# Input projection front end: the RMS-norm, scale, transpose and split of the token tiles turned into a tile-by-tile pipeline

A Trainium2 kernel in raw Bass, reviewed for correctness before it was run.

## The reference

~~~python
import math
import jax
import jax.numpy as jnp
from jax import lax
import numpy as np
D_MODEL = 1024
BATCH = 1
SEQ = 1024
DEPTH = 1
DEC_BATCH = 1
DEC_SEQ = 32
PAST_LEN = 512
CHUNK = 64
EPS = 1e-6
NEG_INF = -1e30
Q_BLOCK = 128
A_HEADS = 8
A_DK = 64
A_DV = 2 * A_DK
S_INNER = 2 * D_MODEL
S_HEAD_P = 64
S_HEADS = S_INNER // S_HEAD_P
S_GROUPS = 4
S_HPG = S_HEADS // S_GROUPS
S_STATE = 128
S_CONV = 4
S_CONV_DIM = S_INNER + 2 * S_GROUPS * S_STATE
P_HEADS = 8
P_NKEYS = 128
P_EXPERTS = P_NKEYS * P_NKEYS
P_DKEY = 128
P_TOPK = 16
P_BLOCK = 256
PLE_DIM = 256
C_Q = A_HEADS * 2 * A_DK
C_K = A_HEADS * 2 * A_DK
C_V = A_HEADS * A_DV
C_Z = S_INNER
C_XBC = S_CONV_DIM
C_DT = S_HEADS
C_GATE = 2 * D_MODEL
IN_COLS = C_Q + C_K + C_V + C_Z + C_XBC + C_DT + C_GATE
SPLIT_AT = (C_Q, C_Q + C_K, C_Q + C_K + C_V, C_Q + C_K + C_V + C_Z,
            C_Q + C_K + C_V + C_Z + C_XBC, C_Q + C_K + C_V + C_Z + C_XBC + C_DT)
kernel_name = 'hybrid_diffattn_ssd_peer_stream_step'
def _rms(xf):
    return xf * lax.rsqrt(jnp.mean(xf * xf, axis=-1, keepdims=True) + EPS)
def rms_norm(x, g):
    return (_rms(x.astype(jnp.float32)) * g.astype(jnp.float32)).astype(x.dtype)
def alibi_slopes():
    return 2.0 ** (-8.0 * (jnp.arange(A_HEADS, dtype=jnp.float32) + 1.0) / A_HEADS)
def diff_scores_apply(q, k, v, q_pos, k_pos, lam):
    s = jnp.einsum('bqhjd,bkhjd->bhjqk', q, k).astype(jnp.float32) * (A_DK ** -0.5)
    dist = jnp.abs(q_pos[:, None] - k_pos[None, :]).astype(jnp.float32)
    bias = -alibi_slopes()[:, None, None, None] * dist
    mask = (k_pos[None, :] // CHUNK) <= (q_pos[:, None] // CHUNK)
    a = jax.nn.softmax(jnp.where(mask, s + bias, NEG_INF), axis=-1)
    w = a[:, :, 0] - lam * a[:, :, 1]
    return jnp.einsum('bhqk,bkhd->bqhd', w.astype(v.dtype), v)
def diff_attention(q, k_all, v_all, q_pos, k_pos, lam, lam_init, sub_g, w_o):
    bsz, lq = q.shape[:2]
    if lq >= Q_BLOCK and lq % Q_BLOCK == 0:
        nb = lq // Q_BLOCK
        qb = jnp.swapaxes(q.reshape(bsz, nb, Q_BLOCK, A_HEADS, 2, A_DK), 0, 1)
        pb = q_pos.reshape(nb, Q_BLOCK)
        ob = lax.map(lambda t: diff_scores_apply(t[0], k_all, v_all, t[1], k_pos, lam), (qb, pb))
        o = jnp.swapaxes(ob, 0, 1).reshape(bsz, lq, A_HEADS, A_DV)
    else:
        o = diff_scores_apply(q, k_all, v_all, q_pos, k_pos, lam)
    o = rms_norm(o, sub_g) * (1.0 - lam_init)
    return o.reshape(bsz, lq, A_HEADS * A_DV) @ w_o
def causal_conv(xbc, past, w, b):
    xp = jnp.concatenate([past.astype(xbc.dtype), xbc], axis=1)
    y = lax.conv_general_dilated(xp, w[:, None, :].astype(xbc.dtype), window_strides=(1,),
                                 padding='VALID', dimension_numbers=('NWC', 'WIO', 'NWC'),
                                 feature_group_count=S_CONV_DIM)
    return jax.nn.silu(y + b.astype(xbc.dtype)), xp[:, -(S_CONV - 1):]
def ssd(x, dt, a, bm, cm, h0, q_len):
    bsz, length = x.shape[:2]
    nc = length // q_len
    xc = jnp.moveaxis(x.reshape(bsz, nc, q_len, S_GROUPS, S_HPG, S_HEAD_P), 1, 0)
    dtc = dt.reshape(bsz, nc, q_len, S_GROUPS, S_HPG)
    dac = jnp.moveaxis(dtc * a.reshape(S_GROUPS, S_HPG), 1, 0)
    dtc = jnp.moveaxis(dtc, 1, 0)
    bc = jnp.moveaxis(bm.reshape(bsz, nc, q_len, S_GROUPS, S_STATE), 1, 0)
    cc = jnp.moveaxis(cm.reshape(bsz, nc, q_len, S_GROUPS, S_STATE), 1, 0)
    causal = jnp.tril(jnp.ones((q_len, q_len), dtype=bool))[None, :, :, None, None]
    def step(h, inp):
        xk, dtk, dak, bk, ck = inp
        acum = jnp.cumsum(dak, axis=1)
        seg = acum[:, :, None] - acum[:, None, :]
        lmat = jnp.exp(jnp.where(causal, seg, -jnp.inf))
        cb = jnp.einsum('blgn,bsgn->blsg', ck, bk)
        m = cb[..., None] * lmat * dtk[:, None]
        y = jnp.einsum('blsgh,bsghp->blghp', m, xk)
        y = y + jnp.einsum('blgn,bghpn->blghp', ck, h) * jnp.exp(acum)[..., None]
        wdec = jnp.exp(acum[:, -1:] - acum) * dtk
        h_new = jnp.exp(acum[:, -1])[..., None, None] * h + jnp.einsum(
            'bsgn,bsghp->bghpn', bk, wdec[..., None] * xk)
        return h_new, y
    h_init = h0.reshape(bsz, S_GROUPS, S_HPG, S_HEAD_P, S_STATE)
    h_fin, ys = lax.scan(step, h_init, (xc, dtc, dac, bc, cc))
    y = jnp.moveaxis(ys, 0, 1).reshape(bsz, length, S_HEADS, S_HEAD_P)
    return y, h_fin.reshape(bsz, S_HEADS, S_HEAD_P, S_STATE)
def ssm_branch(z, xbc, dt_raw, conv_past, h0, lp, q_len):
    bsz, length = z.shape[:2]
    xbc_act, conv_new = causal_conv(xbc, conv_past, lp['conv_w'], lp['conv_b'])
    xs = xbc_act[..., :S_INNER].reshape(bsz, length, S_HEADS, S_HEAD_P).astype(jnp.float32)
    bm = xbc_act[..., S_INNER:S_INNER + S_GROUPS * S_STATE].reshape(
        bsz, length, S_GROUPS, S_STATE).astype(jnp.float32)
    cm = xbc_act[..., S_INNER + S_GROUPS * S_STATE:].reshape(
        bsz, length, S_GROUPS, S_STATE).astype(jnp.float32)
    dt = jax.nn.softplus(dt_raw.astype(jnp.float32) + lp['dt_bias'].astype(jnp.float32))
    a = -jnp.exp(lp['a_log'].astype(jnp.float32))
    y, h_fin = ssd(xs, dt, a, bm, cm, h0.astype(jnp.float32), q_len)
    y = y + lp['d_skip'].astype(jnp.float32)[:, None] * xs
    yg = y.reshape(bsz, length, S_INNER) * jax.nn.silu(z.astype(jnp.float32))
    yg = _rms(yg.reshape(bsz, length, S_GROUPS, S_INNER // S_GROUPS)).reshape(bsz, length, S_INNER)
    yg = (yg * lp['ssm_norm_g'].astype(jnp.float32)).astype(z.dtype)
    return yg @ lp['w_ssm_o'], conv_new, h_fin.astype(z.dtype)
def peer_ffn(h, wq, k1, k2, u, v):
    bsz, length, d = h.shape
    t = h.reshape(-1, d)
    n_tok = t.shape[0]
    nb = -(-n_tok // P_BLOCK)
    t = jnp.pad(t, ((0, nb * P_BLOCK - n_tok), (0, 0))).reshape(nb, P_BLOCK, d)
    half = P_DKEY // 2
    def block(tb):
        q = (tb @ wq).reshape(P_BLOCK, P_HEADS, P_DKEY)
        s1 = jnp.einsum('thd,nd->thn', q[..., :half], k1).astype(jnp.float32)
        s2 = jnp.einsum('thd,nd->thn', q[..., half:], k2).astype(jnp.float32)
        v1, i1 = lax.top_k(s1, P_TOPK)
        v2, i2 = lax.top_k(s2, P_TOPK)
        cand = (v1[..., :, None] + v2[..., None, :]).reshape(P_BLOCK, P_HEADS, P_TOPK * P_TOPK)
        cidx = (i1[..., :, None] * P_NKEYS + i2[..., None, :]).reshape(P_BLOCK, P_HEADS, P_TOPK * P_TOPK)
        sc, pos = lax.top_k(cand, P_TOPK)
        idx = jnp.take_along_axis(cidx, pos, axis=-1)
        g = jax.nn.softmax(sc, axis=-1)
        pre = jnp.einsum('td,thkd->thk', tb, u[idx])
        act = (jax.nn.gelu(pre.astype(jnp.float32)) * g).astype(tb.dtype)
        return jnp.einsum('thk,thkd->td', act, v[idx])
    out = lax.map(block, t).reshape(nb * P_BLOCK, d)[:n_tok]
    return out.reshape(bsz, length, d)
def hybrid_layer(x, p_i, k_past, v_past, conv_past, ssm_past, q_pos, k_pos, ssd_len, lp, lam_init):
    bsz, length = x.shape[:2]
    h = rms_norm(x, lp['norm_mix_g'])
    q, k, v, z, xbc, dt_raw, gates = jnp.split(h @ lp['w_in'], SPLIT_AT, axis=-1)
    q = q.reshape(bsz, length, A_HEADS, 2, A_DK)
    k = k.reshape(bsz, length, A_HEADS, 2, A_DK)
    v = v.reshape(bsz, length, A_HEADS, A_DV)
    k_all = k if k_past is None else jnp.concatenate([k_past.astype(k.dtype), k], axis=1)
    v_all = v if v_past is None else jnp.concatenate([v_past.astype(v.dtype), v], axis=1)
    f32 = jnp.float32
    lam = (jnp.exp(jnp.sum(lp['lam_q1'].astype(f32) * lp['lam_k1'].astype(f32)))
           - jnp.exp(jnp.sum(lp['lam_q2'].astype(f32) * lp['lam_k2'].astype(f32))) + lam_init)
    o_a = diff_attention(q, k_all, v_all, q_pos, k_pos, lam, lam_init, lp['attn_subln_g'], lp['w_attn_o'])
    if conv_past is None:
        conv_past = jnp.zeros((bsz, S_CONV - 1, S_CONV_DIM), x.dtype)
    if ssm_past is None:
        ssm_past = jnp.zeros((bsz, S_HEADS, S_HEAD_P, S_STATE), jnp.float32)
    o_s, conv_new, ssm_new = ssm_branch(z, xbc, dt_raw, conv_past, ssm_past, lp, ssd_len)
    g_a, g_s = jnp.split(gates, 2, axis=-1)
    x = x + (jax.nn.sigmoid(g_a) * o_a + jax.nn.sigmoid(g_s) * o_s) @ lp['w_out']
    x = x + peer_ffn(rms_norm(x, lp['norm_ffn_g']), lp['peer_wq'], lp['peer_k1'], lp['peer_k2'],
                     lp['peer_u'], lp['peer_v'])
    x = x + jax.nn.sigmoid(rms_norm(x, lp['norm_ple_g']) @ lp['ple_w_gate']) * (p_i @ lp['ple_w_proj'])
    return x, k, v, conv_new, ssm_new
def setup_inputs(seed: int = 0) -> dict:
    key = jax.random.key(seed)
    ks = iter(jax.random.split(key, 40))
    f32 = jnp.float32
    def nrm(shape, scale):
        return jax.random.normal(next(ks), shape, f32) * scale
    def gain(shape):
        return 1.0 + 0.02 * jax.random.normal(next(ks), shape, f32)
    dt0 = jnp.exp(jax.random.uniform(next(ks), (DEPTH, S_HEADS), f32)
                  * (math.log(0.1) - math.log(0.001)) + math.log(0.001))
    return {
        'x_prompt': nrm((BATCH, SEQ, D_MODEL), 1.0),
        'x_sample': nrm((DEC_BATCH, DEC_SEQ, D_MODEL), 1.0),
        'p_prompt': nrm((DEPTH, BATCH, SEQ, PLE_DIM), 1.0),
        'p_sample': nrm((DEPTH, DEC_BATCH, DEC_SEQ, PLE_DIM), 1.0),
        'cache_k': nrm((DEPTH, DEC_BATCH, PAST_LEN, A_HEADS, 2, A_DK), 1.0),
        'cache_v': nrm((DEPTH, DEC_BATCH, PAST_LEN, A_HEADS, A_DV), 1.0),
        'state_conv': nrm((DEPTH, DEC_BATCH, S_CONV - 1, S_CONV_DIM), 1.0),
        'state_ssm': nrm((DEPTH, DEC_BATCH, S_HEADS, S_HEAD_P, S_STATE), 0.5),
        'norm_mix_g': gain((DEPTH, D_MODEL)),
        'w_in': nrm((DEPTH, D_MODEL, IN_COLS), D_MODEL ** -0.5),
        'lam_q1': nrm((DEPTH, A_DK), 0.1),
        'lam_k1': nrm((DEPTH, A_DK), 0.1),
        'lam_q2': nrm((DEPTH, A_DK), 0.1),
        'lam_k2': nrm((DEPTH, A_DK), 0.1),
        'attn_subln_g': gain((DEPTH, A_DV)),
        'w_attn_o': nrm((DEPTH, A_HEADS * A_DV, D_MODEL), (A_HEADS * A_DV) ** -0.5),
        'conv_w': nrm((DEPTH, S_CONV, S_CONV_DIM), S_CONV ** -0.5),
        'conv_b': nrm((DEPTH, S_CONV_DIM), 0.02),
        'dt_bias': dt0 + jnp.log(-jnp.expm1(-dt0)),
        'a_log': jnp.log(jax.random.uniform(next(ks), (DEPTH, S_HEADS), f32, 1.0, 16.0)),
        'd_skip': 1.0 + 0.1 * jax.random.normal(next(ks), (DEPTH, S_HEADS), f32),
        'ssm_norm_g': gain((DEPTH, S_INNER)),
        'w_ssm_o': nrm((DEPTH, S_INNER, D_MODEL), S_INNER ** -0.5),
        'w_out': nrm((DEPTH, D_MODEL, D_MODEL), D_MODEL ** -0.5),
        'norm_ffn_g': gain((DEPTH, D_MODEL)),
        'peer_wq': nrm((DEPTH, D_MODEL, P_HEADS * P_DKEY), D_MODEL ** -0.5),
        'peer_k1': nrm((DEPTH, P_NKEYS, P_DKEY // 2), (P_DKEY // 2) ** -0.5),
        'peer_k2': nrm((DEPTH, P_NKEYS, P_DKEY // 2), (P_DKEY // 2) ** -0.5),
        'peer_u': nrm((DEPTH, P_EXPERTS, D_MODEL), D_MODEL ** -0.5),
        'peer_v': nrm((DEPTH, P_EXPERTS, D_MODEL), 0.3),
        'norm_ple_g': gain((DEPTH, D_MODEL)),
        'ple_w_gate': nrm((DEPTH, D_MODEL, D_MODEL), D_MODEL ** -0.5),
        'ple_w_proj': nrm((DEPTH, PLE_DIM, D_MODEL), PLE_DIM ** -0.5),
        'final_norm_g': gain((D_MODEL,)),
    }
def reference(x_prompt, x_sample, p_prompt, p_sample, cache_k, cache_v, state_conv, state_ssm,
              norm_mix_g, w_in, lam_q1, lam_k1, lam_q2, lam_k2, attn_subln_g, w_attn_o,
              conv_w, conv_b, dt_bias, a_log, d_skip, ssm_norm_g, w_ssm_o, w_out,
              norm_ffn_g, peer_wq, peer_k1, peer_k2, peer_u, peer_v,
              norm_ple_g, ple_w_gate, ple_w_proj, final_norm_g):
    def run_group(x, p, ck, cv, cconv, cssm, q_pos, k_pos, ssd_len):
        k_rows, v_rows, conv_rows, ssm_rows = [], [], [], []
        for i in range(DEPTH):
            lp = {
                'norm_mix_g': norm_mix_g[i], 'w_in': w_in[i],
                'lam_q1': lam_q1[i], 'lam_k1': lam_k1[i], 'lam_q2': lam_q2[i], 'lam_k2': lam_k2[i],
                'attn_subln_g': attn_subln_g[i], 'w_attn_o': w_attn_o[i],
                'conv_w': conv_w[i], 'conv_b': conv_b[i], 'dt_bias': dt_bias[i], 'a_log': a_log[i],
                'd_skip': d_skip[i], 'ssm_norm_g': ssm_norm_g[i], 'w_ssm_o': w_ssm_o[i],
                'w_out': w_out[i], 'norm_ffn_g': norm_ffn_g[i], 'peer_wq': peer_wq[i],
                'peer_k1': peer_k1[i], 'peer_k2': peer_k2[i], 'peer_u': peer_u[i], 'peer_v': peer_v[i],
                'norm_ple_g': norm_ple_g[i], 'ple_w_gate': ple_w_gate[i], 'ple_w_proj': ple_w_proj[i],
            }
            lam_init = 0.8 - 0.6 * math.exp(-0.3 * i)
            x, k_new, v_new, conv_new, ssm_new = hybrid_layer(
                x, p[i],
                None if ck is None else ck[i], None if cv is None else cv[i],
                None if cconv is None else cconv[i], None if cssm is None else cssm[i],
                q_pos, k_pos, ssd_len, lp, lam_init)
            k_rows.append(k_new)
            v_rows.append(v_new)
            conv_rows.append(conv_new)
            ssm_rows.append(ssm_new)
        return (rms_norm(x, final_norm_g), jnp.stack(k_rows), jnp.stack(v_rows),
                jnp.stack(conv_rows), jnp.stack(ssm_rows))
    lp_len = x_prompt.shape[1]
    pos_p = jnp.arange(lp_len, dtype=jnp.int32)
    y_prompt, k_prompt, v_prompt, conv_prompt, ssm_prompt = run_group(
        x_prompt, p_prompt, None, None, None, None, pos_p, pos_p, CHUNK)
    ls_len = x_sample.shape[1]
    past = cache_k.shape[2]
    q_pos_s = past + jnp.arange(ls_len, dtype=jnp.int32)
    k_pos_s = jnp.arange(past + ls_len, dtype=jnp.int32)
    y_sample, k_sample, v_sample, conv_sample, ssm_sample = run_group(
        x_sample, p_sample, cache_k, cache_v, state_conv, state_ssm, q_pos_s, k_pos_s, ls_len)
    return (y_prompt, y_sample, k_prompt, v_prompt, conv_prompt, ssm_prompt,
            k_sample, v_sample, conv_sample, ssm_sample)
_drawn_inputs = setup_inputs
def setup_inputs(seed=0):
    import zlib
    import numpy as np
    out = dict(_drawn_inputs(seed))
    spreads = {}
    factors = {'lam_k2': 2.975,
     'attn_subln_g': 13.178,
     'ssm_norm_g': 10.604,
     'norm_ffn_g': 9.847,
     'norm_ple_g': 64.0,
     'final_norm_g': 8.054}
    for name, (base, spread) in spreads.items():
        noise = np.random.default_rng([zlib.crc32(name.encode()), seed]).standard_normal(out[name].shape)
        drawn = base * np.exp(spread * noise) if base else spread * noise
        out[name] = jnp.asarray(drawn.astype(out[name].dtype))
    for name, factor in factors.items():
        out[name] = (out[name] * factor).astype(out[name].dtype)
    return out
~~~

## The kernel before

This version passed the check below.

Parts that the change does not touch are left out, as marked.

~~~python
from contextlib import ExitStack
import numpy as np
import concourse.bass as bass
from concourse import mybir
F32 = mybir.dt.float32
F32R = mybir.dt.float32r
U32 = mybir.dt.uint32
I32 = mybir.dt.int32
ALU = mybir.AluOpType
ACT = mybir.ActivationFunctionType
AX_X = mybir.AxisListType.X
P = 128
D = 1024
DK = D // P
SEQ, DEC, PAST = 1024, 32, 512
T = SEQ + DEC
NPT = SEQ // P
NT = NPT + 1
TP = NT * P
EPS = 1e-6
LAM_INIT = 0.8 - 0.6 * 1.0
H = 8
AK = 64
CH = 64
SIN = 2048
SH, SP_, SG, SN = 32, 64, 4, 128
SCONV, SCD = 4, 3072
PH, PNK, PTOP = 8, 128, 16
PSLOT = PH * PTOP
PLE = 256
C_Q, C_K, C_V, C_Z, C_XBC, C_DT, C_G = 0, 1024, 2048, 3072, 5120, 8192, 8224
IN_COLS = 10272
PANEL = 512
NSPLIT = 3
TS = T // NSPLIT
NEG = -1e30
def rows_of(t):
    return P if t < NPT else DEC
def hold(engine, gate, sem, value):
    engine.wait_ge(sem, value)
    engine.sem_inc(gate, 1)
class Stage:
# ... lines 43 to 52 left out
    def sb(self, name, shape, dt=F32):
        return self.stack.enter_context(self.nc.sbuf_tensor(f"{self.tag}_{name}", shape, dt))
    def ps(self, name, shape, dt=F32):
        return self.stack.enter_context(self.nc.psum_tensor(f"{self.tag}_{name}", shape, dt))
    def sem(self, name):
        self.semaphores.append(self.nc.alloc_semaphore(name=f"{self.tag}_{name}"))
# ... lines 59 to 72 left out
def build_constants(nc, c):
    with Stage(nc, "cst") as s:
        filled, selected = s.sem("filled"), s.sem("selected")
        with nc.Block() as block:
            @block.gpsimd
            def _(pool):
# ... lines 79 to 81 left out
                pool.memset(c.below[:], 1.0).then_inc(filled, 1)
                pool.memset(c.neghalf[:], -0.5).then_inc(filled, 1)
                pool.memset(c.dt[:], 0.0).then_inc(filled, 1)
                pool.wait_ge(filled, 6)
# ... lines 86 to 89 left out
                pool.affine_select(out=c.below[:], in_=c.below[:], compare_op=ALU.is_gt, fill=0.0, base=0,
                                   pattern=[[-1, P]], channel_multiplier=1).then_inc(selected, 1)
                pool.wait_ge(selected, 3)
def project_inputs(nc, io, dr, c):
    NB = 6
    with Stage(nc, "proj") as s:
        xt = s.sb("xt", [P, NT, D])
        hc = [s.sb(f"hc{i}", [P, 4, P]) for i in range(2)]
        wp = s.sb("wp", [P, DK, PANEL])
        wdt = s.sb("wdt", [P, DK, SH])
        hTh, hTr = s.sb("hTh", [P, DK, T]), s.sb("hTr", [P, DK, T])
        wph, wpr = ([s.sb(f"wp{n}{i}", [P, DK, PANEL]) for i in range(2)] for n in ("lead", "rest"))
        wdth, wdtr = s.sb("wdth", [P, DK, SH]), s.sb("wdtr", [P, DK, SH])
        stg = [s.sb(f"stg{i}", [P, PANEL]) for i in range(NB)]
        ss = s.sb("ss", [P, NT])
        rr = s.sb("rr", [P, NT])
        gm = s.sb("gm", [P, DK])
        bank = [s.ps(f"bank{i}", [P, PANEL]) for i in range(NB)]
        tb = [s.ps(f"tb{i}", [P, 4, P]) for i in range(2)]
        x_in, g_in, wdt_in = s.sems("x_in", NT), s.sem("g_in"), s.sem("wdt_in")
        ss_init, ss_done, ms_done, rr_done, xn_done = s.sem("ss_init"), s.sem("ss_done"), s.sem("ms_done"), s.sem("rr_done"), s.sem("xn_done")
        turned, hT_done = s.sem("turned"), s.sem("hT_done")
        panel_in, panel_used = s.sem("panel_in"), s.sems("panel_used", 2)
        mm_done, evac_done, stored = s.sems("mm_done", NB), s.sems("evac_done", NB), s.sems("stored", NB)
        gate, h_split, wdt_split, w_split = s.sem("gate"), s.sem("h_split"), s.sem("wdt_split"), s.sem("w_split")
        def w_cols(base, n=PANEL):
            return io["w_in"][0].rearrange("(k p) n -> p k n", p=P)[:, :, bass.ds(base, n)]
        RUNS = [("qk", 4, C_Q), ("xbc", 6, C_XBC), ("v", 2, C_V), ("z", 4, C_Z), ("g", 4, C_G)]
        UNITS = {"qk": 4 * NSPLIT, "xbc": 4 * NSPLIT, "v": NT, "z": NT, "g": NT}
        def runs(eng, body):
            pairs, visits = 0, 0
            for kind, n, col in RUNS:
                per = 2 * UNITS[kind] // NB
                if n == 2:
                    body(kind, 0, col, pairs, visits)
                else:
                    with eng.Fori(0, n // 2) as i:
                        body(kind, i, col, pairs, visits)
                pairs += n // 2
                visits += per * n // 2
        def per_pair(kind):
            return 2 * UNITS[kind] // NB
        with nc.Block() as block:
            @block.gpsimd
            def _(pool):
                pool.wait_ge(ms_done, 1)
                pool.tensor_tensor(rr[:], ss[:], c.neghalf[:, 0:NT], ALU.pow).then_inc(rr_done, 1)
                def loads(kind, i, col, pairs, visits):
                    for b in range(2):
                        hold(pool, gate, w_split, i * 4 + (4 * pairs + 2 * b + 1))
                        pool.dma_start(wp[:], w_cols(i * (2 * PANEL) + (col + b * PANEL))).then_inc(panel_in, 16)
                runs(pool, loads)
            @block.sync
            def _(sp):
                sp.dma_start(gm[:], io["norm_mix_g"].rearrange("a (k p) -> p (a k)", p=P),
                             allow_slow_non_contiguous=True).then_inc(g_in, 16)
                for t in range(NT):
                    n = rows_of(t)
                    src = io["x_prompt"][0, t * P:(t + 1) * P, :] if t < NPT else io["x_sample"][0]
                    sp.dma_start(xt[0:n, t, :], src).then_inc(x_in[t], 16)
                sp.dma_start(wdt[:], w_cols(C_DT, SH)).then_inc(wdt_in, 16)
                for slot in range(NB):
                    sp.sem_inc(stored[slot], 16)
                def stores(kind, i, col, pairs, visits):
                    U = UNITS[kind]
                    for b in range(2):
                        for u in range(U):
                            j = b * U + u
                            slot = j % NB
                            sp.wait_ge(evac_done[slot], i * per_pair(kind) + (visits + j // NB + 2))
                            if kind in ("qk", "xbc"):
                                blk, sl = divmod(u, NSPLIT)
                                base = (C_XBC - C_V if kind == "xbc" else 0)
                                row = i * (2 * PANEL) + ((col - base) + b * PANEL + blk * P)
                                sp.dma_start(dr["chan"][bass.ds(row, P), sl * TS:(sl + 1) * TS],
                                             stg[slot][:, 0:TS]).then_inc(stored[slot], 16)
                            elif kind == "v":
                                n = rows_of(u)
                                dst = (io["v_prompt_out"][u * P:(u + 1) * P, b * PANEL:(b + 1) * PANEL] if u < NPT
                                       else io["v_sample_out"][:, b * PANEL:(b + 1) * PANEL])
                                sp.dma_start(dst, stg[slot][0:n, :]).then_inc(stored[slot], 16)
                            else:
                                n = rows_of(u)
                                name = "zs" if kind == "z" else "gs"
                                sp.dma_start(dr[name][u * P:u * P + n, bass.ds(i * (2 * PANEL) + b * PANEL, PANEL)],
                                             stg[slot][0:n, :]).then_inc(stored[slot], 16)
                runs(sp, stores)
                total = sum(n // 2 * per_pair(k) for k, n, _ in RUNS)
                for slot in range(NB):
                    sp.wait_ge(stored[slot], 16 * (total + 1))
            @block.vector
            def _(dve):
                dve.memset(ss[:], 0.0).then_inc(ss_init, 1)
                dve.sem_inc(w_split, 1)
                dve.wait_ge(ss_done, NT)
                dve.tensor_scalar(ss[:], ss[:], 1.0 / D, EPS, ALU.mult, ALU.add).then_inc(ms_done, 1)
                dve.wait_ge(rr_done, 1)
                for t in range(NT):
                    n = rows_of(t)
                    dve.tensor_scalar(xt[0:n, t, :], xt[0:n, t, :], rr[0:n, t:t + 1], None, ALU.mult).then_inc(xn_done, 1)
                dve.wait_ge(g_in, 16)
                for t in range(NT):
                    n = rows_of(t)
                    for h in range(2):
                        dve.wait_ge(turned, 2 * t + h + 1)
                        dve.tensor_tensor(hc[h][:, :, 0:n], tb[h][:, :, 0:n],
                                          gm[:, 4 * h:4 * h + 4].unsqueeze(2).broadcast_to([P, 4, n]),
                                          ALU.mult).then_inc(hT_done, 1)
                        dve.wait_ge(hT_done, 2 * t + h + 1)
                        here = slice(t * P, t * P + n)
                        split(dve, hc[h][:, :, 0:n], hTh[:, 4 * h:4 * h + 4, here], hTr[:, 4 * h:4 * h + 4, here],
                              h_split, 4 * t + 2 * h + 1)
                dve.wait_ge(wdt_in, 16)
                split(dve, wdt[:], wdth[:], wdtr[:], wdt_split, 1)
                def panels(kind, i, col, pairs, visits):
                    for b in range(2):
                        dve.wait_ge(panel_used[b], i + (pairs + 1))
                        dve.wait_ge(panel_in, i * 32 + (32 * pairs + 16 * b + 16))
                        split(dve, wp[:], wph[b][:], wpr[b][:], w_split, i * 4 + (4 * pairs + 2 * b + 2))
                runs(dve, panels)
            @block.scalar
            def _(act):
                for b in range(2):
                    act.sem_inc(panel_used[b], 1)
                for slot in range(1, NB):
                    act.sem_inc(evac_done[slot], 1)
                act.wait_ge(ss_init, 1)
                for t in range(NT):
                    n = rows_of(t)
                    act.wait_ge(x_in[t], 16)
                    if t:
                        act.wait_ge(ss_done, t)
                    act.activation(hTr[0:n, 0, 0:D].bitcast(F32R), xt[0:n, t, :], ACT.Square, accum_out=ss[0:n, t:t + 1]).then_inc(ss_done, 1)
                act.wait_ge(mm_done[0], 1)
                act.activation(c.dt[:, 0:NPT, :], bank[0][:, 0:NPT * SH].rearrange("p (t h) -> p t h", h=SH), ACT.Copy)
                act.activation(c.dt[0:DEC, NPT, :], bank[0][0:DEC, NPT * SH:NT * SH], ACT.Copy).then_inc(evac_done[0], 1)
                def evacuate(kind, i, col, pairs, visits):
                    U = UNITS[kind]
                    f = {"z": ACT.Silu, "g": ACT.Sigmoid}.get(kind, ACT.Copy)
                    for j in range(2 * U):
                        slot, u = j % NB, j % U
                        chan = kind in ("qk", "xbc")
                        n, w = (P, TS) if chan else (rows_of(u), PANEL)
                        act.wait_ge(mm_done[slot], i * per_pair(kind) + (visits + j // NB + 1 + (slot == 0)))
                        act.wait_ge(stored[slot], (i * per_pair(kind) + (visits + j // NB + 1)) * 16)
                        act.activation(stg[slot][0:n, 0:w], bank[slot][0:n, 0:w], f).then_inc(evac_done[slot], 1)
                        if u == U - 1:
                            act.sem_inc(panel_used[j // U], 1)
                runs(act, evacuate)
            @block.tensor
            def _(pe):
                for t in range(NT):
                    n = rows_of(t)
                    pe.wait_ge(xn_done, t + 1)
                    for h in range(2):
                        if t:
                            pe.wait_ge(hT_done, 2 * (t - 1) + h + 1)
                        for k in range(4):
                            mm = pe.transpose(tb[h][:, k, 0:n], xt[0:n, t, (4 * h + k) * P:(4 * h + k + 1) * P],
                                              c.ident[0:n, 0:n])
                        mm.then_inc(turned, 1)
                pe.wait_ge(wdt_split, 2)
                pe.wait_ge(h_split, 4 * NT)
                for t in range(NT):
                    n = rows_of(t)
                    here = slice(t * P, t * P + n)
                    mm = product(pe, bank[0][0:n, t * SH:(t + 1) * SH], [(hTh[:, k, here], hTr[:, k, here]) for k in range(DK)],
                                 [(wdth[:, k, :], wdtr[:, k, :]) for k in range(DK)])
                mm.then_inc(mm_done[0], 1)
                def products(kind, i, col, pairs, visits):
                    U = UNITS[kind]
                    for b in range(2):
                        pe.wait_ge(w_split, i * 4 + (4 * pairs + 2 * b + 3))
                        for u in range(U):
                            j = b * U + u
                            slot = j % NB
                            pe.wait_ge(evac_done[slot], i * per_pair(kind) + (visits + j // NB + 1))
                            if kind in ("qk", "xbc"):
                                blk, sl = divmod(u, NSPLIT)
                                cols, toks = slice(blk * P, (blk + 1) * P), slice(sl * TS, (sl + 1) * TS)
                                mm = product(pe, bank[slot][:, 0:TS], [(wph[b][:, k, cols], wpr[b][:, k, cols]) for k in range(DK)],
                                             [(hTh[:, k, toks], hTr[:, k, toks]) for k in range(DK)])
                            else:
                                n = rows_of(u)
                                toks = slice(u * P, u * P + n)
                                mm = product(pe, bank[slot][0:n, :], [(hTh[:, k, toks], hTr[:, k, toks]) for k in range(DK)],
                                             [(wph[b][:, k, :], wpr[b][:, k, :]) for k in range(DK)])
                            mm.then_inc(mm_done[slot], 1)
                runs(pe, products)
def build_distances(nc, negdist):
    with Stage(nc, "dist") as s:
        dist_i, dist_done = s.sem("dist_i"), s.sem("dist_done")
        iot = s.sb("iot", [P, SEQ], I32)
        with nc.Block() as block:
# ... lines 284 to 287 left out
            def _(dve):
                dve.wait_ge(dist_i, 1)
                dve.tensor_copy(negdist[:], iot[:]).then_inc(dist_done, 1)
                dve.wait_ge(dist_done, 1)
                dve.tensor_scalar(negdist[:], negdist[:], 4.0, None, ALU.mult).then_inc(dist_done, 1)
                dve.wait_ge(dist_done, 2)
                dve.scalar_tensor_tensor(out=negdist[:], in0=negdist[:], scalar=-1.0, in1=negdist[:],
# ... lines 295 to 298 left out
def differential_attention(nc, io, dr, c, negdist):
    SAMPLE = NPT
    STEPS = 2 * NT
    KC = PAST // P
# ... lines 303 to 312 left out
    TURNS = len(jobs) // 2
    with Stage(nc, "attn") as s:
# ... lines 315 to 334 left out
        S = [s.ps(f"S{j}", [P, SEQ]) for j in range(2)]
# ... lines 336 to 347 left out
        with nc.Block() as block:
# ... lines 349 to 384 left out
            def _(dve):
# ... lines 386 to 396 left out
                dve.wait_ge(lam_step, 3)
                dve.tensor_scalar(lam[:], lam[:], LAM_INIT, None, ALU.add).then_inc(lam_step, 1)
                dve.wait_ge(lam_step, 4)
                def shape_of(m):
                    n = m % NT
                    return (P, (n + 1) * P, SEQ - (n + 1) * P) if n < SAMPLE else (DEC, PAST + DEC, SEQ - P - PAST)
                def bias_and_max(i, m):
# ... lines 404 to 411 left out
                    for j in range(2):
                        dve.wait_ge(biased[j], step_of(i, m, 2))
                    dve.tensor_scalar(ntop[p][0:r, :], top[p][0:r, :], -AK ** -0.5, None, ALU.mult).then_inc(ntop_done, 1)
                def combine(i, m):
                    p = m % 2
# ... lines 417 to 427 left out
                with dve.Fori(0, H // 2) as i:
                    for m in range(STEPS + 1):
                        if m < STEPS:
                            bias_and_max(i, m)
                        if m % NT == NT - 1:
                            dve.tensor_scalar(negdist[:], negdist[:], 0.5, None, ALU.mult).then_inc(slope_done, 1)
                        if m:
                            combine(i, m - 1)
            @block.scalar
            def _(act):
# ... lines 438 to 443 left out
                def exps(i, m):
# ... lines 445 to 447 left out
                    for j in range(2):
                        act.activation(e[j][p][0:r, 0:W], e[j][p][0:r, 0:W], ACT.Exp, bias=ntop[p][0:r, j:j + 1],
                                       scale=AK ** -0.5, accum_out=tot[p][0:r, j:j + 1]).then_inc(exp_done[j], 1)
                def weights_out(i, m):
                    r = P if m % NT < SAMPLE else DEC
# ... lines 453 to 493 left out
            def _(pe):
# ... lines 495 to 510 left out
                def scores(i, m):
                    b, n = m // NT, m % NT
                    for j in range(2):
                        hold(pe, pe_gate, biased[j], step_of(i, m))
                        half = slice(AK * j, AK * j + AK)
                        if n < SAMPLE:
                            W = (n + 1) * P
# ... lines 518 to 569 left out
def causal_convolution(nc, io, dr, c):
    BLOCKS = SCD // P
    RUNS = [("x", SIN // P), ("B", SG), ("C", SG)]
    PRE = SCONV - 1
    S0 = PRE + SEQ
    LEN = S0 + PRE + DEC
    OUT = LEN - PRE
# ... lines 577 to 730 left out
def step_sizes(nc, io, c, m):
    with Stage(nc, "dt") as s:
        W = [P, NT, SH]
# ... lines 734 to 742 left out
        with nc.Block() as block:
# ... lines 744 to 748 left out
            def _(dve):
# ... lines 750 to 757 left out
                dve.wait_ge(a, 1)
                step(dve.tensor_scalar(u[:], e[:], 1.0, None, ALU.add))
                step(dve.tensor_scalar(d0[:], u[:], -1.0, None, ALU.add))
                step(dve.tensor_scalar(one[:], d0[:], 0.0, None, ALU.is_equal))
                step(dve.tensor_tensor(d0[:], d0[:], one[:], ALU.add))
                step(dve.reciprocal(d0[:], d0[:]))
# ... lines 764 to 770 left out
                dve.wait_ge(a, 3)
                step(dve.tensor_scalar(alog[:], alog[:], -1.0, None, ALU.mult))
                step(dve.tensor_tensor(m.da[:], c.dt[:], wide(alog), ALU.mult))
                assert count[0] == 15
# ... lines 775 to 843 left out
def ssd_scan(nc, io, dr, c, m, sample):
    G = SG
    GH = SH // SG
    GW = GH * SP_
    r = DEC if sample else P
    TL = r
    PAIRS = 1 if sample else NPT // 2
    BODY = 1 if sample else 2
    with Stage(nc, "ssds" if sample else "ssdp") as s:
        xt = [s.sb(f"xt{b}", [P, SIN + G * SN]) for b in range(2)]
        bc = [s.sb(f"bc{b}", [P, 2 * G, TL]) for b in range(2)]
        zt = [s.sb(f"zt{b}", [P, SIN]) for b in range(2)]
        R = [s.sb(f"R{q}", [P, GH, TL]) for q in range(2)]
        L = [s.sb(f"L{q}", [P, GH, TL]) for q in range(2)]
        M = [s.sb(f"M{g}", [P, GH, TL]) for g in range(G)]
# ... lines 859 to 862 left out
        yn = [s.sb(f"yn{b}", [P, SIN]) for b in range(2)]
        ss, ms, rr = (s.sb(n, [P, G]) for n in ("ss", "ms", "rr"))
        skip = s.sb("skip", [P, SH])
        seg = [s.ps(f"seg{q}", [P, GH * TL if not sample else 1024]) for q in range(2)]
# ... lines 867 to 872 left out
        yi_done, yp_done, y_step, hs_done, h_step = (s.sem(n) for n in ("yi_done", "yp_done", "y_step", "hs_done", "h_step"))
        ss_done, ms_done, rr_done, yn_done, state_zero = (s.sem(n) for n in ("ss_done", "ms_done", "rr_done", "yn_done", "state_zero"))
        def tiles(eng, body):
            if sample:
# ... lines 877 to 893 left out
        with nc.Block() as block:
            @block.sync
            def _(sp):
                sp.dma_start(skip[:], io["d_skip"].broadcast_to([P, SH])).then_inc(skip_in, 16)
                def loads(i, b):
                    sp.wait_ge(tile_used[b], i + 1)
                    sp.dma_start(xt[b][0:r, :], dr["xtok"][tok(i, b), :]).then_inc(tile_in[b], 16)
                    sp.dma_start(bc[b][:], dr["bc"].rearrange("(g p) t -> p g t", p=P)[:, :, tok(i, b)]).then_inc(tile_in[b], 16)
                    sp.dma_start(zt[b][0:r, :], dr["zs"][tok(i, b), :]).then_inc(tile_in[b], 16)
# ... lines 903 to 906 left out
            def _(pool):
                pool.wait_ge(skip_in, 16)
                def tile(i, b):
                    pool.wait_ge(tile_in[b], (i + 1) * 48)
                    pool.wait_ge(h_step, val(i, b, 5, 5))
                    pool.tensor_tensor(heads(dx[0:r, :]), heads(xt[b][0:r, 0:SIN]),
                                       skip[0:r, :].unsqueeze(2).broadcast_to([r, SH, SP_]), ALU.mult).then_inc(dx_done, 1)
                    pool.tensor_tensor(heads(wx[0:r, :]), heads(xt[b][0:r, 0:SIN]), by_head(m.wdec, i, b, SP_), ALU.mult).then_inc(wx_done, 1)
                    hold(pool, pool_gate, ss_done, val(i, b, G, G))
                    pool.tensor_scalar(ms[0:r, :], ss[0:r, :], 1.0 / GW, EPS, ALU.mult, ALU.add).then_inc(ms_done, 1)
                    pool.wait_ge(ms_done, val(i, b, 1, 1))
                    pool.tensor_tensor(rr[0:r, :], ms[0:r, :], c.neghalf[0:r, 0:G], ALU.pow).then_inc(rr_done, 1)
                tiles(pool, tile)
            @block.scalar
            def _(act):
# ... lines 922 to 925 left out
                def tile(i, b):
# ... lines 927 to 932 left out
                    for g in range(G):
                        act.wait_ge(y_step, val(i, b, 4 * G, 4 * g + 8))
                        act.activation(yn[b][0:r, of_group(g)], y[b][0:r, of_group(g)], ACT.Square, accum_out=ss[0:r, g:g + 1]).then_inc(ss_done, 1)
                    act.wait_ge(rr_done, val(i, b, 1, 1))
                    for g in range(G):
                        act.activation(yn[b][0:r, of_group(g)], y[b][0:r, of_group(g)], ACT.Copy,
                                       scale=rr[0:r, g:g + 1]).then_inc(yn_done, 1)
                    act.wait_ge(yn_done, val(i, b, G, 3 * G))
                    act.dma_start(dr["yg"][tok(i, b), :], yn[b][0:r, :]).then_inc(yn_stored[b], 16)
                tiles(act, tile)
            @block.vector
            def _(dve):
# ... lines 945 to 953 left out
                def tile(i, b):
# ... lines 955 to 980 left out
                    dve.tensor_tensor(cbm[0:r], cb[0:r, 0:G * TL].rearrange("p (g l) -> p g l", g=G),
                                      c.upper[0:r, 0:TL].unsqueeze(1).broadcast_to([r, G, TL]), ALU.mult).then_inc(cbm_done, 1)
                    dve.tensor_tensor(heads(dtx[0:r, :]), heads(xt[b][0:r, 0:SIN]), by_head(c.dt, i, b, SP_), ALU.mult).then_inc(dtx_done, 1)
                    dve.wait_ge(cbm_done, val(i, b, 1, 2))
                    mix(0)
# ... lines 986 to 1004 left out
            def _(pe):
                pe.sem_inc(seg_done, 2)
                def tile(i, b):
# ... lines 1008 to 1041 left out
                    for g in range(G):
                        hold(pe, pe_gate, h_step, val(i, b, 5, g + 5 if g > 1 else 5))
                        pe.matmul(new_state[g % 2][:, 0:GW], xt[b][0:r, SIN + g * SN:SIN + (g + 1) * SN], wx[0:r, of_group(g)],
                                  start=True, stop=True).then_inc(hs_done, 1)
                tiles(pe, tile)
# ... lines 1047 to 1059 left out
def over_tiles(eng, step):
# ... lines 1061 to 1064 left out
    step(NPT - 1, NPT // 2 - 1, 1, P, DEC)
    step(NPT, NPT // 2, 0, DEC, None)
def tokens(t, r):
    return slice(SEQ, T) if r == DEC else bass.ds(t * P, P)
def mix_branches(nc, io, dr, c):
    OT, YT = D // P, SIN // P
    HALF = 512
    OY = 2 + 4
    with Stage(nc, "mix") as s:
# ... lines 1074 to 1077 left out
        gt = [s.sb(f"gt{b}", [P, 2 * D]) for b in range(2)]
        xt = [s.sb(f"xt{b}", [P, D]) for b in range(2)]
        sq = s.sb("sq", [P, D])
        oT, yT, sT = s.sb("oT", [P, OT, P]), s.sb("yT", [P, YT, P]), s.sb("sT", [P, OT, P])
        ss, ms, rr = (s.sb(n, [P, H]) for n in ("ss", "ms", "rr"))
        tb = [s.ps(f"tb{q}", [P, 4, P]) for q in range(2)]
        oa, os_, xo = (s.ps(n, [P, D]) for n in ("oa", "os", "xo"))
        w_in, g_in, weighted = s.sems("w_in", 3), s.sem("g_in"), s.sem("weighted")
        o_in, y_in, gt_in, xt_in, x1_stored = s.sem("o_in"), s.sem("y_in"), s.sems("gt_in", 2), s.sems("xt_in", 2), s.sems("x1_stored", 2)
        squared, summed, ms_done, rr_done, o_normed = (s.sem(n) for n in ("squared", "summed", "ms_done", "rr_done", "o_normed"))
        oy_turned, oy_out, s_turned, s_out = (s.sem(n) for n in ("oy_turned", "oy_out", "s_turned", "s_out"))
        projected, gated, multiplied, added = (s.sem(n) for n in ("projected", "gated", "multiplied", "added"))
        pe_gate, pool_gate = s.sem("pe_gate"), s.sem("pool_gate")
        with nc.Block() as block:
            @block.sync
            def _(sp):
                sp.dma_start(gsub[:], io["attn_subln_g"].rearrange("a p -> p a"), allow_slow_non_contiguous=True).then_inc(g_in, 16)
                sp.dma_start(gssm[:], io["ssm_norm_g"].rearrange("a (k p) -> p (a k)", p=P), allow_slow_non_contiguous=True).then_inc(g_in, 16)
                for dst, name, q in ((wa, "w_attn_o", 0), (ws, "w_ssm_o", 1), (wo, "w_out", 2)):
                    if q == 1:
# ... lines 1098 to 1100 left out
                def store(t, k, b, r, nxt):
                    sp.wait_ge(added, t + 2)
                    sp.dma_start(dr["x1"][tokens(t, r), :], xt[b][0:r, :]).then_inc(x1_stored[b], 16)
                over_tiles(sp, store)
                for b in range(2):
                    sp.wait_ge(x1_stored[b], 16 * (NT // 2 + 2 - b))
            @block.gpsimd
            def _(pool):
                for b in range(2):
                    pool.sem_inc(x1_stored[b], 16)
                def tile(t, k, b, r, nxt):
# ... lines 1112 to 1116 left out
                    pool.dma_start(yt[0:r, :], dr["yg"][rows, :]).then_inc(y_in, 16)
                    hold(pool, pool_gate, ms_done, t + 1)
                    pool.tensor_tensor(rr[0:r, :], ms[0:r, :], c.neghalf[0:r, 0:H], ALU.pow).then_inc(rr_done, 1)
                    hold(pool, pool_gate, x1_stored[b], (k + 1) * 16)
                    pool.dma_start(xt[b][0:r, :], x).then_inc(xt_in[b], 16)
                    hold(pool, pool_gate, s_turned, t * 2 + 2)
                    pool.dma_start(gt[b][0:r, :], dr["gs"][rows, :]).then_inc(gt_in[b], 16)
                over_tiles(pool, tile)
            @block.vector
            def _(dve):
                dve.sem_inc(gated, 3)
                dve.sem_inc(added, 1)
                dve.sem_inc(o_normed, 1)
                dve.wait_ge(g_in, 32)
                dve.wait_ge(w_in[0], 16)
                dve.tensor_scalar(wa[:].rearrange("p k n -> p (k n)"), wa[:].rearrange("p k n -> p (k n)"), gsub[:, 0:1],
                                  1.0 - LAM_INIT, ALU.mult, ALU.mult).then_inc(weighted, 1)
                def norm(t, r):
                    dve.wait_ge(squared, t + 1)
                    dve.tensor_reduce(ss[0:r, :], sq[0:r, :].rearrange("p (h v) -> p h v", h=H), AX_X, ALU.add).then_inc(summed, 1)
                    dve.wait_ge(summed, t + 1)
                    dve.tensor_scalar(ms[0:r, :], ss[0:r, :], 1.0 / P, EPS, ALU.mult, ALU.add).then_inc(ms_done, 1)
                    dve.wait_ge(rr_done, t + 1)
                    o3 = ot[0:r, :].rearrange("p (h v) -> p h v", h=H)
                    dve.tensor_tensor(o3, o3, rr[0:r, :].unsqueeze(2).broadcast_to([r, H, P]), ALU.mult).then_inc(o_normed, 1)
                def gate(t, k, b, r):
                    g = gt[b]
# ... lines 1144 to 1150 left out
                def add(t, k, b, r):
                    dve.wait_ge(xt_in[b], (k + 1) * 16)
                    dve.wait_ge(multiplied, t + 2)
                    dve.tensor_tensor(xt[b][0:r, :], xt[b][0:r, :], xo[0:r, :], ALU.add).then_inc(added, 1)
                def tile(t, k, b, r, nxt):
                    if nxt:
# ... lines 1157 to 1162 left out
                for k in range(YT):
                    dve.tensor_scalar(ws[:, k, :], ws[:, k, :], gssm[:, k:k + 1], None, ALU.mult).then_inc(weighted, 1)
                over_tiles(dve, tile)
                add(NPT, NPT // 2, 0, DEC)
            @block.scalar
            def _(act):
                act.sem_inc(s_out, 4)
                def square(t, r):
                    act.wait_ge(o_in, t * 16 + 16)
                    act.activation(sq[0:r, :], ot[0:r, :], ACT.Square).then_inc(squared, 1)
                def tile(t, k, b, r, nxt):
                    act.wait_ge(projected, t * 2 + 2)
# ... lines 1175 to 1246 left out
def retrieve_and_finish(nc, io, dr, c):
    CHUNK8 = 8
    ITS = PSLOT // CHUNK8
    HALF = 512
    PREP_ACT, PREP_PE, PREP_DVE = 10, 6, 7
    FIN_ACT, FIN_PE, FIN_DVE = 10, 6, 15
    TK = 22
    TK_NEG = 14
    with Stage(nc, "peer") as s:
# ... lines 1256 to 1297 left out
        PIECES = {0: [("prepare", 0), ("finish", 0)], 1: [("prepare", 1)], 2: [("prepare", 2)],
                  3: [("finish", 1)], 4: [("finish", 2)]}
        CHOSEN = {3: 0, 4: 1, 5: 2, 7: 3}
        SAMPLE_PIECES = {0: [("finish", 0), ("finish", 1)], 1: [("finish", 2)]}
# ... lines 1302 to 1339 left out
        with nc.Block() as block:
# ... lines 1341 to 1372 left out
            def _(pool):
# ... lines 1374 to 1377 left out
                def iteration(t, b, r, i, q):
# ... lines 1379 to 1383 left out
                    for table, ring, arrived, used in (("peer_u", u, u_in, u_done), ("peer_v", v, v_in, v_done)):
                        for k in range(CHUNK8):
                            hold(pool, pool_gate, used, g * CHUNK8 + (k + 1))
                            pool.indirect_dma_start(ring[k][:], None, io[table][0], bass.IndirectOffsetOnAxis(
                                ap=stage[q][:, k:k + 1], axis=0)).then_inc(arrived[k], 16)
                def tile(t, k, b, r, nxt):
                    if isinstance(t, int) and t == 0:
                        first_heads(pool, iteration, nothing, nothing)
                    elif nxt:
                        heads(pool, iteration, t, b, r, nothing, nothing, None)
                    else:
                        hold(pool, pool_gate, idx_done, NT * PH + 1)
                        sample_heads(iteration, b, nothing, None)
                over_tiles(pool, tile)
            @block.vector
            def _(dve):
# ... lines 1400 to 1405 left out
                def rsqrt(step, ms, root, tmp, act_sem, act_val):
                    step(dve.tensor_scalar(ms, ms, 1.0 / D, EPS, ALU.mult, ALU.add))
                    dve.wait_ge(act_sem, act_val)
                    step(dve.reciprocal(root, tmp))
# ... lines 1410 to 1430 left out
                def choose(t, b, r, i):
# ... lines 1432 to 1455 left out
                    step(dve.tensor_copy(topf[0:r], topi[0:r]))
                    step(dve.tensor_scalar(negbest[0:r, :], best[0:r, 0:1], -1.0, None, ALU.mult))
                    assert done[0] == TK_NEG, done
                    dve.tensor_scalar(ab[0:r, 0, :], pos[0:r, :], 4, None, ALU.logical_shift_right)
# ... lines 1460 to 1529 left out
                for k in range(DK):
                    dve.tensor_scalar(wg[:, k, :], wg[:, k, :], gple[:, k:k + 1], None, ALU.mult).then_inc(once, 1)
                over_tiles(dve, tile)
                for part in range(4):
                    finish(NPT, DEC, part)
            @block.scalar
            def _(act):
# ... lines 1537 to 1539 left out
                def prepare(t, k, b, copies, part):
                    a = t * PREP_ACT
                    if part == 0:
                        act.wait_ge(x1_in[b], k * 16 + 16 * copies)
                        act.activation(h2[b][:], x1[b][:], ACT.Square, accum_out=pss[:]).then_inc(prep_act, 1)
                        act.wait_ge(prep_dve, t * PREP_DVE + 1)
                        act.activation(pt[:], pss[:], ACT.Sqrt).then_inc(prep_act, 1)
# ... lines 1547 to 1558 left out
                def choose(t, b, r, i):
                    n = t * PH + i
                    act.wait_ge(tk, n * TK + TK_NEG)
                    act.activation(ex[0:r, :], best[0:r, :], ACT.Exp, bias=negbest[0:r, 0:1], accum_out=tot[0:r, :]).then_inc(exp_done, 1)
                def iteration(t, b, r, i, q):
                    g = count(t, i, q)
# ... lines 1565 to 1573 left out
                def finish(t, r, part):
                    d, p = t * FIN_DVE, t * FIN_PE + 3
                    if part == 0:
                        act.wait_ge(acc_out, t + 2)
                        if r == DEC:
                            act.wait_ge(fin_dve, d)
                        act.activation(h3[0:r, :], x2[0:r, :], ACT.Square, accum_out=fss[0:r, :]).then_inc(fin_act, 1)
                        act.wait_ge(fin_dve, d + 1)
                        act.activation(ft[0:r, :], fss[0:r, :], ACT.Sqrt).then_inc(fin_act, 1)
# ... lines 1583 to 1595 left out
                    else:
                        act.wait_ge(fin_dve, d + 8)
                        act.activation(h3[0:r, :], y[0:r, :], ACT.Square, accum_out=fss[0:r, :]).then_inc(fin_act, 1)
                        act.wait_ge(fin_dve, d + 9)
                        act.activation(ft[0:r, :], fss[0:r, :], ACT.Sqrt).then_inc(fin_act, 1)
# ... lines 1601 to 1719 left out
class Held:
    def __init__(self, nc, whole, front):
        def sb(stack, name, shape, dt=F32):
            return stack.enter_context(nc.sbuf_tensor(name, shape, dt))
# ... lines 1724 to 1729 left out
SCRATCH = {
# ... lines 1731 to 1750 left out
_INS = ["x_prompt", "x_sample", "p_prompt", "p_sample", "cache_k", "cache_v", "state_conv", "state_ssm",
# ... lines 1752 to 1755 left out
_OUTS = [("y_prompt_out", (SEQ, D), (1, SEQ, D)),
# ... lines 1757 to 1765 left out
def kernel(**inputs):
# ... lines 1767 to 1772 left out
    for name in _INS:
        a = _np.ascontiguousarray(inputs[name])
        arrays[f"in_{name}_dram"] = a
        io[name] = nc.dram_tensor(f"in_{name}_dram", a.shape, _mybir.dt.from_np(a.dtype), kind="ExternalInput").ap()
    for i, (name, shape, _) in enumerate(_OUTS):
        io[name] = nc.dram_tensor(f"out_{i}_dram", shape, F32, kind="ExternalOutput").ap()
    io["cache_k2"] = io["cache_k"].rearrange("a b t h j d -> (a b t) (h j d)")
    io["cache_v2"] = io["cache_v"].rearrange("a b t h d -> (a b t) (h d)")
    dr = {name: nc.dram_tensor(f"scratch_{name}", shape, F32, kind="Internal").ap() for name, shape in SCRATCH.items()}
# ... lines 1782 to 1786 left out
~~~

## The change

The front of `project_inputs` no longer waits for all nine sums of squares before it normalises. Each token tile now flows through on its own: ScalarE squares it, VectorE forms the mean, GpSimd takes the power, VectorE scales, TensorE transposes, and VectorE applies the gain and splits. VectorE staggers these stages by one tile, so that the GpSimd and TensorE latencies hide behind work on neighbouring tiles. The discarded output of the square moves from `hTr`, which is now filled early, to `wpr[1]`, which is idle until the panels start.

~~~diff
--- before.py
+++ after.py
@@ -131,10 +131,11 @@
             return 2 * UNITS[kind] // NB
         with nc.Block() as block:
             @block.gpsimd
             def _(pool):
-                pool.wait_ge(ms_done, 1)
-                pool.tensor_tensor(rr[:], ss[:], c.neghalf[:, 0:NT], ALU.pow).then_inc(rr_done, 1)
+                for t in range(NT):
+                    pool.wait_ge(ms_done, t + 1)
+                    pool.tensor_tensor(rr[:, t:t + 1], ss[:, t:t + 1], c.neghalf[:, t:t + 1], ALU.pow).then_inc(rr_done, 1)
                 def loads(kind, i, col, pairs, visits):
                     for b in range(2):
                         hold(pool, gate, w_split, i * 4 + (4 * pairs + 2 * b + 1))
                         pool.dma_start(wp[:], w_cols(i * (2 * PANEL) + (col + b * PANEL))).then_inc(panel_in, 16)
@@ -178,18 +179,9 @@
                 for slot in range(NB):
                     sp.wait_ge(stored[slot], 16 * (total + 1))
             @block.vector
             def _(dve):
-                dve.memset(ss[:], 0.0).then_inc(ss_init, 1)
-                dve.sem_inc(w_split, 1)
-                dve.wait_ge(ss_done, NT)
-                dve.tensor_scalar(ss[:], ss[:], 1.0 / D, EPS, ALU.mult, ALU.add).then_inc(ms_done, 1)
-                dve.wait_ge(rr_done, 1)
-                for t in range(NT):
-                    n = rows_of(t)
-                    dve.tensor_scalar(xt[0:n, t, :], xt[0:n, t, :], rr[0:n, t:t + 1], None, ALU.mult).then_inc(xn_done, 1)
-                dve.wait_ge(g_in, 16)
-                for t in range(NT):
+                def by_channel(t):
                     n = rows_of(t)
                     for h in range(2):
                         dve.wait_ge(turned, 2 * t + h + 1)
                         dve.tensor_tensor(hc[h][:, :, 0:n], tb[h][:, :, 0:n],
@@ -198,8 +190,22 @@
                         dve.wait_ge(hT_done, 2 * t + h + 1)
                         here = slice(t * P, t * P + n)
                         split(dve, hc[h][:, :, 0:n], hTh[:, 4 * h:4 * h + 4, here], hTr[:, 4 * h:4 * h + 4, here],
                               h_split, 4 * t + 2 * h + 1)
+                dve.memset(ss[:], 0.0).then_inc(ss_init, 1)
+                dve.sem_inc(w_split, 1)
+                for t in range(NT + 2):
+                    if t < NT:
+                        dve.wait_ge(ss_done, t + 1)
+                        dve.tensor_scalar(ss[:, t:t + 1], ss[:, t:t + 1], 1.0 / D, EPS, ALU.mult, ALU.add).then_inc(ms_done, 1)
+                    if 1 <= t <= NT:
+                        n = rows_of(t - 1)
+                        dve.wait_ge(rr_done, t)
+                        dve.tensor_scalar(xt[0:n, t - 1, :], xt[0:n, t - 1, :], rr[0:n, t - 1:t], None, ALU.mult).then_inc(xn_done, 1)
+                    if t == 2:
+                        dve.wait_ge(g_in, 16)
+                    if t >= 2:
+                        by_channel(t - 2)
                 dve.wait_ge(wdt_in, 16)
                 split(dve, wdt[:], wdth[:], wdtr[:], wdt_split, 1)
                 def panels(kind, i, col, pairs, visits):
                     for b in range(2):
@@ -218,9 +224,9 @@
                     n = rows_of(t)
                     act.wait_ge(x_in[t], 16)
                     if t:
                         act.wait_ge(ss_done, t)
-                    act.activation(hTr[0:n, 0, 0:D].bitcast(F32R), xt[0:n, t, :], ACT.Square, accum_out=ss[0:n, t:t + 1]).then_inc(ss_done, 1)
+                    act.activation(wpr[1][0:n, 0:2, :].bitcast(F32R), xt[0:n, t, :].rearrange("p (a b) -> p a b", b=PANEL), ACT.Square, accum_out=ss[0:n, t:t + 1]).then_inc(ss_done, 1)
                 act.wait_ge(mm_done[0], 1)
                 act.activation(c.dt[:, 0:NPT, :], bank[0][:, 0:NPT * SH].rearrange("p (t h) -> p t h", h=SH), ACT.Copy)
                 act.activation(c.dt[0:DEC, NPT, :], bank[0][0:DEC, NPT * SH:NT * SH], ACT.Copy).then_inc(evac_done[0], 1)
                 def evacuate(kind, i, col, pairs, visits):
~~~

## The check

The check is the build for the chip, then a run in the instruction-level simulator with its race detector on. The run must end, and the outputs must be finite and agree with the reference within bounds. The ways it can end:

A. it passes
B. a data race: two accesses to the same memory (SBUF, PSUM or DRAM) that nothing orders, a PSUM bank conflict among them
C. a semaphore race: a wait that different increments can meet, or an increment or clear that is not ordered with a wait and can change what the wait sees
D. deadlock or hang: instructions wait on each other for ever, whether the build finds the cycle, the simulator stops, or the run times out
E. NaN or inf turns up in an output or on the way
F. wrong values: finite, but they differ from the reference by more than the check allows
G. a read of memory that was never written or still holds another tile's data, or an access out of bounds
H. the build refuses the kernel: no space, an operand or instruction that the hardware rules do not allow, or a check of the builder such as low-precision accumulation
I. the chip stops the program with an error

## The review, before the run

Least trusted is the relocated square: `wpr[1][0:n, 0:2, :].bitcast(F32R)` with a reshaped input and `accum_out`.

**Scratch in `wpr[1]`.**
- Size: 2 × 512 = 1024 elements, equal to D. The input becomes `[n, 2, 512]`, so the shapes agree.
- Writers: ScalarE now, and later VectorE's `split(dve, wp[:], wph[b][:], wpr[b][:], ...)`.
- `panel_used[1]` is raised before the squares, so that semaphore does not order the two writers.
- VectorE itself does. It passes `dve.wait_ge(ss_done, t + 1)` with t = 8, value 9, before it reaches `runs(dve, panels)`.
- TensorE reads `wpr` only after `w_split` reaches 3 or more, which comes after the split.
- Successive squares are ordered by `act.wait_ge(ss_done, t)`.
- The old scratch had to move, because `hTr` is now written at t = 2 while squares are still running.
- The accumulator must sum both free dimensions into one column. The skill page "ScalarE activation tables" says the accumulator adds results along the free dim. The two rows are also contiguous in both operands. The other `accum_out` calls with visible slices are 2-D, so some doubt remains.

**`ss`.** The memset precedes the squares through `ss_init`. Column t is written by ScalarE, rewritten by VectorE after `ss_done` reaches t+1, and read by GpSimd after `ms_done` reaches t+1. While VectorE rewrites column t, ScalarE touches later columns only. Rows 32 to 127 of column 8 hold zero from the memset, so the power sees EPS and stays finite.

**`rr`.** GpSimd increments `rr_done` once per column, nine in all. VectorE's wait for t before scaling tile t−1 covers columns 0 to t−1. `neghalf` already served columns 0:NT.

**`xt`.** The in-place scale of tile t−1 follows its square, because VectorE waited for `ss_done` ≥ t one trip earlier. The load precedes that through `x_in`. TensorE reads the tile after `xn_done` reaches its index plus one.

**Loop bounds.** `range(NT + 2)` gives t = 0..10. Means run at t = 0..8, scales at t = 1..9 for tiles 0..8, and `by_channel` at t = 2..10 for tiles 0..8. Each happens exactly nine times.

**Deadlock.**
- ScalarE's squares depend only on the loads, `ss_init` and its own count.
- GpSimd needs `ms_done` t+1, issued on trip t. VectorE needs that result on trip t+1.
- `by_channel(t−2)` needs `turned` 2(t−2)+1 and +2. TensorE needs `xn_done` t−1 for these, raised on trip t−1.
- TensorE also needs `hT_done` for tile t−3, raised on trip t−1. No wait points at a later trip.

**`tb`, `hc`, `h_split`.** `by_channel` keeps the old body and tile order. `tb[h]` is rewritten only after `hT_done` reaches 2(t−1)+h+1. `hc[h]` is reused in the same VectorE order as before, with extra instructions in between. `h_split` still totals 36, which is the `4 * NT` TensorE waits for. `g_in` is awaited before the first gain multiply.

**PSUM.** Two `tb` and six `bank` tensors fill eight banks, unchanged. A matmul output cannot share a bank with a concurrent VectorE read, because each `tb` is its own bank and is guarded both ways.

**Semaphore ownership.** `ss_done`, `ms_done`, `rr_done` and `xn_done` each have one incrementing engine, and every wait is a monotone threshold.

**GpSimd order.** The panel load still follows the powers and still needs `w_split` ≥ 1, raised early by VectorE. It reads nothing the powers write.

**Numerics.** The same operations run on the same values, by column instead of all at once. The junk output keeps its F32R view.

A 0.89, B 0.03, C 0.01, D 0.01, E 0.01, F 0.02, G 0.01, H 0.02, I 0.00

Forecast: A.

## The result

The version passed the check.

## Which parts matter

Each of these was run through the same check:

- the change without its part at lines 135 to 136 (from `pool.wait_ge(ms_done, 1)`) of the kernel before: failed with a data race ("RaceCondition: Single-core race (core 0) / WRITE(proj_ss) without proper synchronization with prior op READ(proj_ss) which is Pool instruction #16, but this WRITE is only synchronized with Pool instructions through #14. / Prior Instruction I-94 :  PL TensorTensor wait:S[proj_ms_done]>=1 out=[dt.float32@proj_rr_set:[[9, 128], [1, 9]]] in=[dt.float32@proj_ss_set:[[9, 128], [1, 9]], dt.float32@neghalf_set:[[16, 128], [1, 9]]] op=AluOpType.pow  update:S[proj_rr_done]++1")
- the change without its part at lines 202 to 202 (from `dve.wait_ge(wdt_in, 16)`) of the kernel before: deadlocked ("DeadlockException: Deadlock detected! / simulate(): machine quiescent with 31 timeline(s) still parked — deadlock: /   core 0 I-100: parked on DeviceAcquire { device: Engine { engine: Pool, component: WAIT_STAGE }, role: OTHER, parts: DeviceParts { mask: 65535, mode: 0 } }")

## Why

**The sums in `ss`.** Three engines share this small tile, and now at the same time.
- ScalarE writes column t through `accum_out=ss[0:n, t:t + 1]`. VectorE rewrites that column after `dve.wait_ge(ss_done, t + 1)`. GpSimd reads it after `pool.wait_ge(ms_done, t + 1)`.
- Nothing orders GpSimd's read of column t with VectorE's write of column t+1. Before that write VectorE has waited only for `rr_done` ≥ t, which covers columns up to t−1. The two are safe because they touch different columns.
- The first run with a part left out decides this. There the old full-width power stays, and the detector reports an unordered WRITE of `proj_ss` against GpSimd's READ `in=[dt.float32@proj_ss_set:[[9, 128], [1, 9]]]`. That operand spans all nine columns.
- The message does not say whether the unordered write was ScalarE's or VectorE's. By the code it was ScalarE's: VectorE's mean of column 1 waits for `ss_done` ≥ 2, and ScalarE's square that raises it writes column 1 first.
- The old power would also raise `rr_done` only once, while VectorE now waits for it up to 9. That would hang, but the race was reported first.

**The scales in `rr`.** GpSimd increments `rr_done` once per column, and VectorE reads column t−1 after `dve.wait_ge(rr_done, t)`. GpSimd may be writing a later column meanwhile. Again the columns are disjoint.

**The scratch of the square.** With the early split, `by_channel(0)` writes `hTr` on VectorE's trip t = 2. Of the nine squares it is ordered after only the first three (`ss_done` ≥ 3), so squares of later tiles may still be running. The old output `hTr[0:n, 0, 0:D]` overlaps the bytes of the split's k = 0 row, so leaving it there should race (not run). The new output is in `wpr[1]`. Its next writer is the panel split, which VectorE reaches only after `ss_done` ≥ 9, waited for on trip t = 8.

**The accumulator over two rows.** The square now runs over `[n, 2, 512]`. If only part had been summed, every scale would be wrong, and the K and V outputs with it. The outputs agreed, so in the simulator both rows are summed.

**In-place scaling of `xt`.** Tile t−1 is scaled on trip t. Its square raised `ss_done` to t, and VectorE waited for that on trip t−1. TensorE reads the tile after `xn_done`.

**Trip counts.** `range(NT + 2)` gives trips 0 to 10: means on 0–8, scales on 1–9, `by_channel` on 2–10. One trip fewer would leave the last tile unsplit, and `pe.wait_ge(h_split, 4 * NT)` would not be met (not run).

**The second run.** Line 202 marks where the new VectorE block is inserted, so leaving that part out removes the memset, the first `w_split` increment, the means, the scales and the calls of `by_channel`.
- GpSimd's first wait in this block is `pool.wait_ge(ms_done, t + 1)` with t = 0. The only code that raises `ms_done` is in the missing block.
- ScalarE's wait on `ss_init` has lost its increment too.
- The message shows I-100 parked on GpSimd's wait stage, among 31 parked timelines. It does not name the instruction holding that stage.
- This shows that the block is needed. It does not test the stagger or the scratch buffer.

**Not settled.** No run isolates the move to `wpr[1]`, the two-trip delay of `by_channel`, or any gain in time. The body of `split` is left out, so its increments are inferred from the counts waited for.

## On a chip

The print leaves open how VectorE's back-to-back instructions inside `split` are ordered. The skill page "VectorE: DVE Perf Modes" says a same-engine read-after-write without a semaphore can return stale data. The visible `hc` read is guarded by `dve.wait_ge(hT_done, 2 * t + h + 1)`, but the body of `split` is not shown.

## The review in hindsight

The forecast was right. The deciding steps were following `ss` column by column, counting the trips of `range(NT + 2)` for each stage, and finding that VectorE passes `ss_done` ≥ 9 before it rewrites `wpr[1]`.

There is one small gap. The check of `ss` says of column t "read by GpSimd after `ms_done` reaches t+1", which covers only the write before the read. It does not say what keeps GpSimd's read of column t apart from VectorE's later mean of column t+1. No semaphore does; only the narrow slice `ss[:, t:t + 1]` does, and the first run with a part left out failed when that slice stayed full width.

The doubt over the two-row accumulator was fair, and the pass settles it for the simulator. The review gave the right reason for moving the square's output off `hTr`, though no run tested that move.

## What to carry to other kernels

When a whole-tile step becomes a per-column pipeline, narrow every engine's access together with the semaphore counts. A consumer left at full width races with producers of later columns unless it is ordered with all of them, as the run with the old power showed. Check both directions for each column: the write before the read, and the read against the next write, which may be kept apart only by disjoint columns. Check too that every semaphore waited for still has its increment, since dropping the block that raised them deadlocked the kernel.
